# A change to a kernel

A Trainium2 kernel in Tile. Each change is traced through the code before it is run; then its result is given, and at the end why.

## The inputs

From the reference program:

~~~python
D_MODEL = 1024
BATCH = 1
SEQ = 512
DEPTH = 1
ATTN_HEADS = D_MODEL // 256
ATTN_HEAD_DIM = 64
ATTN_V_DIM = 2 * ATTN_HEAD_DIM
ATTN_QK_WIDTH = ATTN_HEADS * 2 * ATTN_HEAD_DIM
ATTN_V_WIDTH = ATTN_HEADS * ATTN_V_DIM
Q_BLOCK = 128
NEG_INF = -1e30
REL_BUCKETS = 32
REL_MAX_DISTANCE = 128
SSM_GROUP_CH = 16
SSM_WIDTH = D_MODEL // 2
SSM_GROUPS = SSM_WIDTH // SSM_GROUP_CH
SSM_STATE = 64
SSM_DT_MIN = 1e-3
SSM_DT_MAX = 1e-1
SSM_EIG_MAX_RE = -1e-4
N_BRANCHES = 2
SPLIT_Q = ATTN_QK_WIDTH
SPLIT_K = SPLIT_Q + ATTN_QK_WIDTH
SPLIT_V = SPLIT_K + ATTN_V_WIDTH
SPLIT_U = SPLIT_V + SSM_WIDTH
IN_WIDTH = SPLIT_U + N_BRANCHES * D_MODEL
MOE_GROUPS = 4
MOE_EXPERTS_PER_GROUP = 8
MOE_EXPERTS = MOE_GROUPS * MOE_EXPERTS_PER_GROUP
MOE_TOP_K = 2
MOE_D_FF = D_MODEL // 2
MOE_BLOCK = 256
NORM_EPS = 1e-6
SUBLN_EPS = 1e-5
kernel_name = 'hybrid_diffattn_s5_hiermoe_block'
~~~

The reference program's inputs, by name, type and shape:

~~~text
x: float32 [1, 512, 1024]
c: float32 [1, 1024]
w_ada: float32 [1, 1024, 6144]
b_ada: float32 [1, 6144]
norm1_g: float32 [1, 1024]
w_in: float32 [1, 1024, 4096]
rel_bias: float32 [32, 4]
lambda_q1: float32 [1, 64]
lambda_k1: float32 [1, 64]
lambda_q2: float32 [1, 64]
lambda_k2: float32 [1, 64]
subln_g: float32 [1, 128]
ssm_lambda_re: float32 [1, 32, 64]
ssm_lambda_im: float32 [1, 32, 64]
ssm_log_step: float32 [1, 32]
ssm_b_re: float32 [1, 32, 64, 16]
ssm_b_im: float32 [1, 32, 64, 16]
ssm_c_re: float32 [1, 32, 16, 64]
ssm_c_im: float32 [1, 32, 16, 64]
ssm_d: float32 [1, 32, 16]
w_glu: float32 [1, 512, 1024]
w_proj_attn: float32 [1, 512, 1024]
w_proj_ssm: float32 [1, 512, 1024]
w_out: float32 [1, 1024, 1024]
norm2_g: float32 [1, 1024]
w_router_group: float32 [1, 1024, 4]
b_router_group: float32 [1, 4]
w_router_expert: float32 [1, 4, 1024, 8]
b_router_expert: float32 [1, 4, 8]
w_expert_in: float32 [1, 32, 1024, 1024]
w_expert_out: float32 [1, 32, 512, 1024]
final_g: float32 [1024]
~~~

## The kernel

This version passes the check below. Parts that the changes do not touch are left out, as marked.

~~~python
import math
from contextlib import ExitStack
import concourse.bass as bass
import concourse.tile as tile
from concourse import mybir
from concourse._compat import with_exitstack
F32 = mybir.dt.float32
F32R = mybir.dt.float32r
BF16 = mybir.dt.bfloat16
I32 = mybir.dt.int32
AF = mybir.ActivationFunctionType
OP = mybir.AluOpType
AX = mybir.AxisListType
PSUM = bass.MemoryType.PSUM
DRAM = bass.MemoryType.DRAM
T, D = 512, 1024
KC = D // 128
NT = T // 128
NE = 32
CAP = 64
H = 4
NST = 16
MAGIC = 12582912.0
TWO_PI = 2.0 * math.pi
# ... lines 25 to 28 left out
LAMBDA_INIT = 0.8 - 0.6 * math.exp(-0.3 * 0)
SUBLN_EPS = 1e-5
LN2_HI = 0.693359375
LN2_LO = math.log(2.0) - LN2_HI
NWS = 4
NWH = 4
RING = 17
FREED = [*range(4, 17), 0, 1, 2, 3]
FA, FB = 3, 3
XG = {0: 0, 1: 1, 3: 2, 5: 3}
GIVE = [(), (), (0, ), (1, ), (2, 3), (4, ), (5, ), (6, 7)]
COL = {"c": 0, "bada": 8, "g1": 24, "subg": 32, "lre": 33, "lim": 49, "ls": 65, "dsk": 81, "ident": 85, "sel": 213}
NCOL = 217
CST = {"iota": 0, "ustr": 512, "tri": 640, "tri4": 704, "i64": 720, "tok": 784, "m32": 792}
NCST = 824
def _ap(t, off, pat):
    a = t[:] if not isinstance(t, bass.AP) else t
    return bass.AP(tensor=a.tensor, offset=a.offset + off, ap=pat)
@with_exitstack
def hybrid_block(ctx: ExitStack, tc: tile.TileContext, x, cols, cst, ada_a, ada_b, b_rows, bc_rows, lamv, relb,
                 onehot, units, rw, rb, bpad, cpad, w_ein, w_eout, out, dbg=None):
    nc = tc.nc
    V, S, G, TE = nc.vector, nc.scalar, nc.gpsimd, nc.tensor
    dbg = dbg or {}
    def dump(name, t):
        if name in dbg:
            nc.sync.dma_start(dbg[name], t)
    per = ctx.enter_context(tc.tile_pool(name="per", bufs=1))
    psum = ctx.enter_context(tc.tile_pool(name="psum", bufs=1, space=PSUM))
    dram = ctx.enter_context(tc.tile_pool(name="dram", bufs=1, space=DRAM))
    def bank(i, shape=(128, 512), name=None):
        return psum.tile(list(shape), F32, tag=f"b{i}", name=name or f"bank{i}")
    p1 = ExitStack()
    late = p1.enter_context(tc.tile_pool(name="late", bufs=1))
    split = p1.enter_context(tc.tile_pool(name="split", bufs=1))
    early = p1.enter_context(tc.tile_pool(name="early", bufs=1))
    mid = p1.enter_context(tc.tile_pool(name="mid", bufs=1))
    def t1(tag, shape, dt=F32, name=None):
        pool = late if tag[:-1] == "tmp" else mid if tag[:-1] in ("BT", "CT", "sgA", "xs") else early
        return pool.tile(list(shape), dt, tag=tag, name=name or tag)
    def tt(o, a, b, op, eng=None):
        return (eng or V).tensor_tensor(o, a, b, op=op)
    def ts(o, a, s1, op0, s2=None, op1=None, eng=None):
        (eng or V).tensor_scalar(o, a, s1, s2, op0=op0, **({"op1": op1} if op1 is not None else {}))
    def stt(o, a, s, b, op0, op1, **k):
        V.scalar_tensor_tensor(o, a, s, b, op0=op0, op1=op1, **k)
    def f32(a):
        return a.bitcast(F32)
    colt = per.tile([128, NCOL], F32, name="colt")
    nc.sync.dma_start(colt, cols)
    xs = [per.tile([128, D], F32, name=f"X{i}", tag=f"X{i}") for i in range(NT)]
    for i in range(NT):
        nc.sync.dma_start(xs[i], x[i * 128:(i + 1) * 128, :])
    cstt = per.tile([128, NCST], F32, name="cstt")
# ... lines 83 to 85 left out
    def col(name, n=1, off=0):
        return colt[:, COL[name] + off:COL[name] + off + n]
    def const(name, v, dt=F32, shape=(128, 1)):
        t = per.tile(list(shape), dt, name=name)
        V.memset(t, v)
        return t
    eps6 = const("eps6", 1e-6)
    halfpi = const("halfpi", math.pi / 2)
    NU = 52
    wu, wst, gate1 = {}, {}, []
    def load(u):
        if u not in wst:
            wst[u] = mid.tile([128, 1024], F32, tag="WS", bufs=NWS, name=f"ws{u}")
            nc.sync.dma_start(wst[u], units[u])
    def unit(u):
# ... lines 101 to 107 left out
        hi = split.tile([128, 1024], F32R, tag="WH", bufs=NWH, name=f"wh{u}")
        lo = split.tile([128, 1024], F32R, tag="WL", bufs=NWH, name=f"wl{u}")
# ... lines 110 to 113 left out
    def ahead(u):
        for v in range(u, min(u + 2, NU)):
            unit(v)
    def blk(b, n=1):
        if b % 8 == 0:
            ahead(b // 8)
        hi, lo = unit(b // 8)[(b % 8) // 4]
        o = 128 * (b % 4)
        return hi[:, o:o + 128 * n], lo[:, o:o + 128 * n]
    def mm3(o, w, xx, start, stop, w_first=True):
        wh, wl = w
        xh, xl = xx
        prs = ((wh, xh), (wh, xl), (wl, xh))
        for i, (a, b) in enumerate(prs):
            if not w_first:
                a, b = b, a
            TE.matmul(o, a, b, start=start and i == 0, stop=stop and i == 2)
    def mm3x(o, st, mv, start, stop):
        (sh, sl), (mh, ml) = st, mv
        for i, (a, b) in enumerate(((sh, mh), (sh, ml), (sl, mh))):
            TE.matmul(o, a, b, start=start and i == 0, stop=stop and i == 2)
    cact = early.tile([128, KC], F32, name="cact")
    S.activation(cact, col("c", 8), AF.Silu)
    c32 = early.tile([128, KC, 32], F32, name="c32")
    V.tensor_copy(c32, cact[:, :, None].to_broadcast([128, KC, 32]))
    def sl(t, i):
        return t[:, i]
    def pair(shape=(128, 2, 512), name="pair"):
        return psum.tile(list(shape), F32, tag="b23", name=name)
    def two(i, name):
        if i == 0:
            return [bank(0, name=name), bank(1, name=name)]
        t = pair(name=name)
        return [t[:, 0], t[:, 1]]
    prm = early.tile([128, 32, NST], F32, name="prm")
    names = ("lr", "st", "mag", "ang", "k", "r", "ar", "sn", "cs", "are", "aim", "fh", "fl", "f4h", "f4l", "den", "nr",
             "cor", "coi", "t0", "t1", "mag4", "c1i", "c2r", "c2i", "c3r", "c3i", "c4r", "c4i")
    P_ = {n: prm[:, i] for i, n in enumerate(names)}
    lre, lim, lst = col("lre", NST), col("lim", NST), col("ls", NST)
    ki = early.tile([128, NST], I32, name="ki")
    def exp_(o, v, k, r):
        ts(r, v, -87.0, OP.max, 88.0, OP.min)
        ts(k, r, 1.0 / math.log(2.0), OP.mult, MAGIC, OP.add)
        ts(k, k, -MAGIC, OP.add)
        stt(r, k, -LN2_HI, r, OP.mult, OP.add)
        stt(r, k, -LN2_LO, r, OP.mult, OP.add)
        ts(o, r, 1.0 / 5040, OP.mult)
        for f in (720, 120, 24, 6, 2, 1):
            stt(o, o, 1.0 / f, r, OP.add, OP.mult)
        ts(ki, k, 127.0, OP.add)
        ts(ki, ki, 23, OP.logical_shift_left)
        stt(o, o, 1.0, ki.bitcast(F32), OP.add, OP.mult)
    def params_a():
        p = P_
        ts(p["lr"], lre, -1e-4, OP.min)
        exp_(p["st"], lst, p["k"], p["t1"])
        tt(p["t0"], p["lr"], p["st"], OP.mult)
        exp_(p["mag"], p["t0"], p["k"], p["t1"])
        tt(p["ang"], lim, p["st"], OP.mult)
# ... lines 173 to 218 left out
    def w32(a, t0, n):
        return a[:, t0:t0 + n, None].to_broadcast([128, n, 32])
    def rsqrt(o, v, tmp):
        ts(o.bitcast(I32), v.bitcast(I32), -0.5, OP.mult, 1597463007.0, OP.add)
        for _ in range(3):
            stt(tmp, o, -0.5, v, OP.mult, OP.mult)
            tt(tmp, tmp, o, OP.mult)
            stt(o, tmp, 1.5, o, OP.add, OP.mult)
    st4 = per.tile([128, 4, NT], F32, name="st4")
# ... lines 228 to 236 left out
    tx = [late.tile([128, 512], F32, tag="mag", bufs=2, name="tx") for i in range(2)]
    BE = [[], []]
    CA = [[t1(f"{a}T{i}", [128, NST // 2, 4, 32], name="CA") for i in range(2)] for a in "BC"]
    G_ = []
    def cmul(o_re, o_im, a_re, a_im, b_re, b_im, tmp):
        tt(o_re, a_re, b_re, OP.mult)
        tt(tmp, a_im, b_im, OP.mult)
        tt(o_re, o_re, tmp, OP.subtract)
        tt(o_im, a_re, b_im, OP.mult)
        tt(tmp, a_im, b_re, OP.mult)
        tt(o_im, o_im, tmp, OP.add)
    def load_bc():
        nc.sync.dma_start(bp, bpad)
    def powers(o, src_, key, m, q, half, tmp):
        t0, n = NST // 2 * half, NST // 2
        a, b = (w32(P_[f"{key}{m}{w}"], t0, n) for w in "ri")
        x_, y_ = (src_[:, ri].rearrange("p (t h) -> p t h", h=32)[:, t0:t0 + n] for ri in range(2))
        cmul(o[0][:, :, q], o[1][:, :, q], a, b, x_, y_, tmp.rearrange("p (t h) -> p t h", h=32)[:, :n])
    def setup_b(half):
        for tg in (("gate2", "xs1"), ("X2", "X3"))[half]:
            pool = mid if tg == "xs1" else per
            BE[half].append(pool.tile([128, NST // 2, 4, 32], F32, tag=tg, name="BE"))
        for q in range(4):
            powers(BE[half], bp, "k", 3 - q, q, half, tx[0])
    def setup_c():
        c0 = per.tile([128, 2, 512], F32, tag="X1", name="c0")
        nc.sync.dma_start(c0, cpad)
        ts(c0[:, 1], c0[:, 1], -1.0, OP.mult)
        return c0
    def setup_g(c0, half):
# ... lines 267 to 275 left out
        gt = late.tile([128, 2, 128], F32, tag="mag", bufs=2, name="gt")
# ... lines 277 to 282 left out
        for c in range(2):
            i = 2 * half + c
            g = per.tile([128, 4, 4, 32], F32, tag=("P0", "rt")[c], name="G") if half else t1(f"v{2 + c}", [128, 4, 4, 32], name="G")
# ... lines 286 to 291 left out
    def bT(a, c):
        return a[:, 4 * c:4 * c + 4][:, :, None].to_broadcast([128, 4, 128])
# ... lines 294 to 309 left out
    hh, hl = (per.tile([128, KC, T], F32R, tag=a, name=a) for a in ("hh", "hl"))
    def hT(k):
        return hh[:, k], hl[:, k]
    ADA_TAGS = [["sgA0", "sgA1", "xs0", "xs1"], [("k0", "k1"), ("k2", "k3"), ("v0", "v1"), ("v2", "v3")],
# ... lines 314 to 339 left out
    gsc = early.tile([128, 4, 2, 2], F32, name="gsc")
    def mod_quarter(cc):
# ... lines 342 to 348 left out
        row = early.tile([128, 128], F32, tag="mrow", name="mrow")
# ... lines 350 to 357 left out
    def xpose_x(k):
        xTp[k] = bank(7, name="xT")
        for i in range(NT):
            TE.transpose(xTp[k][:, i * 128:(i + 1) * 128], xs[i][:, k * 128:(k + 1) * 128], ident)
    def make_h(k):
        g = gsc[:, k // 2, 0, k % 2:k % 2 + 1]
        s_ = gsc[:, k // 2, 1, k % 2:k % 2 + 1]
        hf = late.tile([128, T], F32, tag="hf", bufs=2, name="hf")
        S.activation(hT(k)[0], xTp[k], AF.Identity, scale=g, bias=s_)
        S.activation(hf, xTp[k], AF.Identity, scale=g, bias=s_)
        tt(hT(k)[1], hf, f32(hT(k)[0]), OP.subtract)
    acc = two(0, "acc0") + two(1, "acc2") + [bank(m, name=f"acc{m}") for m in (4, 5)]
    def group0(k):
        for m in range(6):
            mm3(acc[m], blk(6 * k + m), hT(k), k == 0, k == KC - 1)
# ... lines 373 to 385 left out
    setup_b(0)
    table(0)
    setup_b(1)
    uT = []
    for c in range(4):
        t = t1(f"u{c}", [128, T])
        S.copy(t, acc[c])
        uT.append(t)
    qT, kT, vt = [None] * 4, [None] * 4, [None] * 4
    def q_evac(h, ps):
        qT[h] = t1(f"q{h}", [128, T])
        S.activation(qT[h], ps, AF.Copy, scale=0.125)
    q_evac(0, acc[4])
    q_evac(1, acc[5])
    dump("u", uT[0])
    dump("q", qT[0])
    flip = [0]
    def abank(name="acc"):
        flip[0] ^= 1
        return bank(flip[0], name=name)
    def in_chunk(b0):
        ps = abank()
        for k in range(KC):
            mm3(ps, blk(b0 + k), hT(k), k == 0, k == KC - 1)
            tick()
        return ps
    def do_qk(m):
        ps = in_chunk(48 + 8 * m)
        if m < 2:
            q_evac(2 + m, ps)
        else:
            kT[m - 2] = t1(f"k{m - 2}", [128, T], name=f"kT{m - 2}")
            S.copy(kT[m - 2], ps)
    def do_v():
        ps = [bank(b, name="vps") for b in (0, 1, 5, 6)]
        for k in range(KC):
            xh, xl = hT(k)
            vw = blk(96 + 4 * k, 4)
            for i in range(NT):
                tk = slice(i * 128, (i + 1) * 128)
                mm3x(ps[i], (xh[:, tk], xl[:, tk]), vw, k == 0, k == KC - 1)
                tick()
        for i in range(NT):
            vt[i] = t1(f"v{i}", [128, T], name=f"vt{i}")
            S.copy(vt[i], ps[i])
    SGS = ["BT0", "BT1", "CT0", "CT1"]
    SGA = ["sgA0", "sgA1", "xs0", "xs1"]
    thA, thS = [None] * 4, [None] * 4
    def gate_steps(br, m):
        lst_, tg = ((thA, SGA[m // 2]), (thS, SGS[m // 2]))[br]
        ps = abank()
        for k in range(KC):
            mm3(ps, blk(128 + 64 * br + 8 * m + k), hT(k), k == 0, k == KC - 1)
            yield
        if m % 2 == 0:
            lst_[m // 2] = t1(tg, [128, 2, T], name=f"th{br}{m}")
        S.activation(lst_[m // 2][:, m % 2], ps, AF.Tanh, scale=0.5)
    ygh, ygl = [None] * 4, [None] * 4
    U, W, c0 = {}, {}, setup_c()
    def ssm_in(c):
        U[c] = t1(f"v{c % 2}", [128, 4, 128], name="us")
        for j in range(4):
            for q in range(4):
                S.copy(U[c][32 * q:32 * q + 32, j], uT[c][32 * j:32 * j + 32, q::4])
        W[c] = t1("AD0", [128, 2, 4, 128], name="W")
        ps = pair((128, 2, 4, 128), "bt")
        for ri in range(2):
            for j in range(4):
                b = BE[c // 2][ri][:, 4 * (c % 2) + j].rearrange("p q h -> p (q h)")
                TE.transpose(ps[:, ri, j], b, ident)
            S.copy(W[c][:, ri], ps[:, ri])
    def ssm_rotate(c):
        z = per.tile([128, 2, 4, 128], F32, tag="X0", name="z")
        bu = pair((128, 2, 4, 128), "bu")
        for ri in range(2):
            for j in range(4):
                TE.matmul(bu[:, ri, j], W[c][:, ri, j], U[c][:, j], start=True, stop=True)
        m12 = t1("tmp0", [128, 2, 4, 128], name="m12")
        m34 = t1("tmp1", [128, 2, 4, 128], name="m34")
        cs, sn = cosT[c], sinT[c]
        tt(m12[:, 0], bu[:, 0], cs, OP.mult)
        tt(m34[:, 1], bu[:, 0], sn, OP.mult)
        tt(m12[:, 1], bu[:, 1], sn, OP.mult)
        tt(m34[:, 0], bu[:, 1], cs, OP.mult)
        tt(z[:, 0], m12[:, 0], m12[:, 1], OP.add)
        tt(z[:, 1], m34[:, 0], m34[:, 1], OP.subtract)
        return z
    def ssm_scan(c, z):
        mg = late.tile([128, 4, 128], F32, tag="mag", bufs=2, name="mag")
        V.tensor_copy(mg, bT(P_["mag4"], c))
        V.memset(mg[:, :, 0:1], 0.0)
        mgf = mg.rearrange("p j b -> p (j b)")
        for ri in range(2):
            v = z[:, ri].rearrange("p j b -> p (j b)")
            V.tensor_tensor_scan(v, mgf, v, 0.0, op0=OP.mult, op1=OP.add)
    def ssm_back(c, z):
        x_ = t1("xs0", [128, 2, 4, 128], name="xri")
        V.memset(x_[:, :, :, 0:1], 0.0)
        m12 = t1("tmp0", [128, 2, 4, 128], name="m12")
        m34 = t1("tmp1", [128, 2, 4, 128], name="m34")
        cs, sn = cosT[c], sinT[c]
        tt(m12[:, 0], z[:, 0], cs, OP.mult)
        tt(m12[:, 1], z[:, 1], sn, OP.mult)
        tt(m34[:, 0], z[:, 1], cs, OP.mult)
        tt(m34[:, 1], z[:, 0], sn, OP.mult)
        for ri, m, op in ((0, m12, OP.subtract), (1, m34, OP.add)):
            tt(x_[:, ri, :, 1:128], m[:, 0, :, 0:127], m[:, 1, :, 0:127], op)
        return x_
    def ssm_y(c, x_):
        yp = bank(4, (128, 4, 128), "yp")
        for j in range(4):
            for ri in range(2):
                TE.matmul(yp[:, j], CA[c // 2][ri][:, 4 * (c % 2) + j].rearrange("p q h -> p (q h)"), x_[:, ri, j], start=ri == 0,
                          stop=False)
            TE.matmul(yp[:, j], G_[c][:, j].rearrange("p q h -> p (q h)"), U[c][:, j], start=False, stop=True)
        f = late.tile([128, T], F32, tag="hf", bufs=2, name="yf")
        for j in range(4):
            for p in range(4):
                S.activation(f[32 * j:32 * j + 32, p::4], yp[32 * p:32 * p + 32, j], AF.Gelu_apprx_tanh)
        ygh[c] = t1(f"u{c}", [128, T], F32R, name=f"ygh{c}")
        ygl[c] = t1(f"cos{c}", [128, T], F32R, name=f"ygl{c}")
        S.copy(ygh[c], f)
        tt(ygl[c], f, f32(ygh[c]), OP.subtract)
    def ssm_steps():
        z, x_ = None, None
        ssm_in(0)
        for c in range(4):
            z = ssm_rotate(c)
            if c + 1 < 4:
                ssm_in(c + 1)
            yield
            ssm_scan(c, z)
            yield
            if c:
                ssm_y(c - 1, x_)
                bias_load(c - 1)
                yield
            x_ = ssm_back(c, z)
            yield
            if c == 0:
                for p in range(4):
                    for half in range(2):
                        powers(CA[half], c0, "c", p + 1, p, half, tx[1])
                        yield
                for half in range(2):
                    setup_g(c0, half)
                    yield
            if c + 1 < 4:
                table(c + 1)
                yield
        ssm_y(3, x_)
        bias_load(3)
        yield
    mrd = dram.tile([4, D], F32, name="mrd")
    mvb = {}
    AD_TAGS = ["sgA0", "sgA1", "gate2", "X1"]
    def ada_unit(i):
        r, k = i // 8, i % 8
        if k == 0:
            mvb[r] = bank(7, (128, 256), name="mvb")
        tg = AD_TAGS[i % (2 if i < 16 else 4)]
        st = (mid if tg[:3] == "sgA" else per).tile([128, 1024], F32, tag=tg, name="adaw")
        nc.sync.dma_start(st, ada_b[i])
        for j in range(4):
            TE.matmul(mvb[r][32 * j:32 * j + 32], c32[:, k], st[:, 256 * j:256 * j + 256], start=k == 0, stop=k == KC - 1,
                      skip_group_check=True)
        if k == 7:
            mr = early.tile([128, 256], F32, tag="mr", name="mr")
            nc.sync.dma_start(mr, _ap(b_rows, r * D, [[256, 4], [0, 32], [1, 256]]))
            tt(mr, mvb[r], mr, OP.add)
            nc.sync.dma_start(mrd[r:r + 1].rearrange("o (j n) -> (o j) n", j=4), mr[0:128:32])
    oht = mid.tile([33, 640], F32, tag="WS", bufs=NWS, name="oht")
    rbt = early.tile([33, H], F32, name="rbt")
    nc.sync.dma_start(oht, onehot)
    nc.sync.dma_start(rbt, relb)
    lamt = early.tile([128, 4, 64], F32, name="lamt")
    nc.sync.dma_start(lamt, _ap(lamv, 0, [[0, 128], [64, 4], [1, 64]]))
    tv = mid.tile([4, 640], F32, tag="WS", bufs=NWS, name="tv")
    for j in range(2):
        ps = bank(5 + j, (4, 320), "tvp")
        TE.matmul(ps, rbt, oht[:, 320 * j:320 * j + 320], start=True, stop=True)
        S.copy(tv[:, 320 * j:320 * j + 320], ps)
    tvd = dram.tile([4, 640], F32, name="tvd")
    nc.sync.dma_start(tvd, tv)
    bsd = dram.tile([H, 128, T], F32, name="bsd")
    nc.sync.dma_start(bsd, _ap(tvd, 127, [[640, H], [-1, 128], [1, T]]))
    Bt = {}
    def bias_load(h):
        Bt[h] = t1(f"sin{h}", [128, T], name=f"B{h}")
        nc.sync.dma_start(Bt[h], bsd[h])
    lmt = per.tile([128, 8], F32, name="lmt")
    for j in range(2):
        V.tensor_tensor_reduce(lamt[:, 2 * j], lamt[:, 2 * j], lamt[:, 2 * j + 1], 1.0, 0.0, OP.mult, OP.add,
                               lmt[:, j:j + 1])
    S.activation(lmt[:, 2:4], lmt[:, 0:2], AF.Exp)
    stt(lmt[:, 4:5], lmt[:, 2:3], LAMBDA_INIT, lmt[:, 3:4], OP.add, OP.subtract)
    nlam = lmt[:, 5:6]
    ts(nlam, lmt[:, 4:5], -1.0, OP.mult)
    g08 = lmt[:, 6:7]
    ts(g08, col("subg"), 1.0 - LAMBDA_INIT, OP.mult)
    NSTEP, NSSM, NADA = 112,29,84
    steps = ssm_steps()
    done = [0]
    def tick():
        n = done[0]
        done[0] += 1
        if n >= NSTEP:
            return
        if (n + 1) * NSSM // NSTEP > n * NSSM // NSTEP:
            next(steps, None)
        if n < NADA and (n + 1) * 32 // NADA > n * 32 // NADA:
            ada_unit(n * 32 // NADA)
    for m in range(6):
        do_qk(m)
    do_v()
    for m in range(4):
        for _ in gate_steps(0, m):
            tick()
    yah, yal = [None] * 4, [None] * 4
    pps, sms, wTs, pvs, r0s, ofs = {}, {}, {}, {}, {}, {}
    def attn_scores(h, qb):
        if qb == 0:
            r0s[h] = early.tile([128, 5 * NT], F32, tag="r0", bufs=2, name="r0")
        n = 128 * (qb + 1)
        pp = pps[h, qb] = per.tile([128, 2, T], F32, tag=f"X{qb}", name="pp")
        sm = early.tile([128, 8], F32, tag="sm", bufs=4, name="sm")
        ps = two(1, "sc")
        for m in range(2):
            r = slice(64 * m, 64 * m + 64)
            TE.matmul(ps[m][:, :n], qT[h][r, 128 * qb:128 * qb + 128], kT[h][r, :n], start=True, stop=True)
        for m in range(2):
            V.tensor_tensor_reduce(pp[:, m, :n], ps[m][:, :n], Bt[h][:, T - n:], 1.0, -3e38, OP.add, OP.max, sm[:, m:m + 1])
        ts(sm[:, 2:4], sm[:, 0:2], -1.0, OP.mult)
        for m in range(2):
            S.activation(pp[:, m, :n], pp[:, m, :n], AF.Exp, bias=sm[:, 2 + m:3 + m], accum_out=sm[:, 4 + m:5 + m])
        V.reciprocal(sm[:, 6:8], sm[:, 4:6])
        stt(sm[:, 7:8], sm[:, 4:5], sm[:, 7:8], nlam, OP.mult, OP.mult)
        stt(pp[:, 0, :n], pp[:, 1, :n], sm[:, 7:8], pp[:, 0, :n], OP.mult, OP.add)
        sms[h, qb] = sm
    def attn_turn(h, qb):
        tp = bank(7, (128, 4, 128), "wtp")
        for kb in range(qb + 1):
            TE.transpose(tp[:, kb], pps[h, qb][:, 0, 128 * kb:128 * kb + 128], ident)
        wTs[h, qb] = t1(f"tmp{qb % 2}", [128, NT, 128], name="wT")
        S.copy(wTs[h, qb][:, :qb + 1], tp[:, :qb + 1])
    def attn_values(h, qb):
        if qb == 0:
            pvs[h] = bank(4 + h % 2, (128, NT, 128), "pv")
            ofs[h] = late.tile([128, NT, 128], F32, tag="mag", bufs=2, name="of")
        r0 = r0s[h]
        for kb in range(qb + 1):
            TE.matmul(pvs[h][:, qb], wTs[h, qb][:, kb], vt[kb][:, 128 * h:128 * h + 128], start=kb == 0, stop=kb == qb)
        S.activation(ofs[h][:, qb], pvs[h][:, qb], AF.Copy, scale=sms[h, qb][:, 6:7])
        V.tensor_tensor_reduce(scr2, ofs[h][:, qb], ofs[h][:, qb], 1.0, 0.0, OP.mult, OP.add, r0[:, 4 + qb:5 + qb])
    def attn_norm(h):
        r0 = r0s[h]
        ts(r0[:, 4:8], r0[:, 4:8], 1.0 / 128, OP.mult, SUBLN_EPS, OP.add)
        rsqrt(r0[:, 8:12], r0[:, 4:8], r0[:, 12:16])
        for qb in range(NT):
            ts(ofs[h][:, qb], ofs[h][:, qb], r0[:, 8 + qb:9 + qb], OP.mult)
    def attn_out(h):
        tp = bank(6, (128, NT, 128), "otp")
        for qb in range(NT):
            TE.transpose(tp[:, qb], ofs[h][:, qb], ident)
        f = late.tile([128, T], F32, tag="hf", bufs=2, name="of")
        yah[h] = t1(f"q{h}", [128, T], F32R, name=f"yah{h}")
        yal[h] = t1(f"k{h}", [128, T], F32R, name=f"yal{h}")
        tpf = tp.rearrange("p a b -> p (a b)")
        S.activation(yah[h], tpf, AF.Copy, scale=g08)
        ts(f, tpf, g08, OP.mult)
        dump(f"o{h}", f)
        tt(yal[h], f, f32(yah[h]), OP.subtract)
    ysh, ysl = [None] * 4, [None] * 4
    def fill_steps():
        for br, m in [(0, m) for m in range(4, 8)] + [(1, m) for m in range(8)]:
            for _ in gate_steps(br, m):
                yield
        for i in range(4):
            pl, pg = two(i % 2, "plg")
            for o, ps in ((0, pg), (4, pl)):
                for k in range(4):
                    mm3(ps, blk(256 + 8 * i + o + k), (ygh[k], ygl[k]), k == 0, k == 3)
                    yield
                if ps is pg:
                    th = late.tile([128, T], F32, tag="mag", bufs=2, name="thg")
                    S.activation(th, pg, AF.Tanh, scale=0.5)
            f = late.tile([128, T], F32, tag="hf", bufs=2, name="ysf")
            stt(f, th, 1.0, pl, OP.add, OP.mult)
            dump(f"ysf{i}", f)
            ysh[i] = t1(f"v{i}", [128, T], F32R, name=f"ysh{i}")
            ysl[i] = t1(f"sin{i}", [128, T], F32R, name=f"ysl{i}")
            S.copy(ysh[i], f)
            tt(ysl[i], f, f32(ysh[i]), OP.subtract)
    fills = fill_steps()
    def fill(n):
        for _ in range(n):
            next(fills, None)
    scr2 = early.tile([128, 128], F32, name="scr2")
    seq = [(h, qb) for h in range(H) for qb in range(NT)]
    NA = len(seq)
    with tc.manual_schedule(engines={mybir.EngineType.PE}):
        for t in range(NA + 3):
            if 2 <= t < NA + 2:
                attn_values(*seq[t - 2])
                if t % 4 == 1:
                    attn_norm(t // 4 - 1)
            if t < NA:
                attn_scores(*seq[t])
            fill(FA)
            if t == 1:
                for _ in steps:
                    pass
            if 1 <= t < NA + 1:
                attn_turn(*seq[t - 1])
            if t >= 4 and t % 4 == 2:
                attn_out(t // 4 - 1)
            fill(FB)
        for _ in fills:
            pass
    xs = [per.tile([128, D], F32, name=f"x1_{i}", tag=f"X{i}") for i in range(NT)]
    for i in range(NT):
        nc.sync.dma_start(xs[i], x[i * 128:(i + 1) * 128, :])
    gate1.append(t1("tmp0", [128, D], name="gate1"))
    g2s = t1("tmp1", [128, D], name="g2s")
    sh2 = [late.tile([128, T], F32, tag="mag", bufs=2, name=f"sh2{i}") for i in range(2)]
    g2row = mid.tile([128, D], F32, tag="WS", bufs=NWS, name="g2row")
    nc.sync.dma_start(g2row, _ap(bc_rows, 0, [[0, 128], [1, D]]))
    nc.sync.dma_start(gate1[0], _ap(mrd, 0, [[0, 128], [1, D]]))
    for q in range(2):
        nc.sync.dma_start(sh2[q], _ap(mrd, D + T * q, [[0, 128], [1, T]]))
    nc.sync.dma_start(g2s, _ap(mrd, 2 * D, [[0, 128], [1, D]]))
    rows16 = per.tile([16, 128], F32, name="rows16")
    nc.sync.dma_start(rows16[0:8], _ap(mrd, 3 * D, [[128, 8], [1, 128]]))
    nc.sync.dma_start(rows16[8:16], bc_rows[1:2].rearrange("o (j c) -> (o j) c", c=128))
    stt(g2s, g2s, 1.0, g2row, OP.add, OP.mult)
    mh, ml = (per.tile([128, NT, D], F32R, tag=a, name=b) for a, b in (("hh", "mh"), ("hl", "ml")))
    for i in range(4):
        m2s = []
        for m in (2 * i, 2 * i + 1):
            pA, pS = two(m % 2, "pAS")
            for k in range(4):
                mm3(pA, blk(288 + 8 * m + k), (yah[k], yal[k]), k == 0, k == 3)
            for k in range(4):
                mm3(pS, blk(288 + 8 * m + 4 + k), (ysh[k], ysl[k]), k == 0, k == 3)
            a = t1(f"u{m % 2}", [128, T], name="ma")
            b = t1(f"u{2 + m % 2}", [128, T], name="mb")
            m2 = t1(f"cos{m % 4}", [128, T], name="m2")
            stt(a, thA[i][:, m % 2], 1.0, pA, OP.add, OP.mult)
            stt(b, thS[i][:, m % 2], 1.0, pS, OP.add, OP.mult)
            stt(m2, b, 0.5, a, OP.mult, OP.add)
            dump(f"m2_{m}", m2)
            m2s.append(m2)
        for j in range(2):
            cs = slice(256 * i + 128 * j, 256 * i + 128 * j + 128)
            v = m2s[j].rearrange("p (i t) -> p i t", t=128)
            S.activation(mh[:, :, cs], v, AF.Copy, scale=0.5)
            stt(ml[:, :, cs], v, 0.5, f32(mh[:, :, cs]), OP.mult, OP.subtract)
    rwt = late.tile([128, KC, 36], F32, name="rwt")
    nc.sync.dma_start(rwt, rw)
    crow = late.tile([128, 36], F32, name="crow")
    nc.sync.dma_start(crow, _ap(rb, 0, [[0, 128], [1, 36]]))
    ubf = late.tile([128, 128], BF16, name="ubf")
    V.tensor_copy(ubf, cstt[:, CST["ustr"]:CST["ustr"] + 128])
    obf = per.tile([128, 128], BF16, name="obf")
    V.memset(obf, 1.0)
    Msum = [per.tile([128, NE], BF16, name=f"Ms{i}") for i in range(NT)]
    Rm = per.tile([128, NT, NE], F32, name="Rm")
    Cw = per.tile([128, NT, NE], F32, name="Cw")
    cwt = per.tile([128, NT, NE // 2, 6], F32R, name="cwt")
    nx = per.tile([128, NT, 8], F32, name="nx")
    rt, nrt = per.tile([128, 592], F32, tag="rt", name="rt"), [0]
    def part(n, *sh_):
        a = rt[:, nrt[0]:nrt[0] + n]
        nrt[0] += n
        names = "abc"[:len(sh_)]
        return a.rearrange(f"p ({' '.join(names)}) -> p {' '.join(names)}", **dict(zip(names, sh_)))
    La = part(NT * 36, NT, 36)
    rk32 = part(NT * 32, NT, 4, 8)
    oga = part(NT * 4, NT, 4)
    zz = part(8 * NT, 8, NT)
    e4 = part(NT * 4, NT, 4)
    o1, o2 = (part(NT * 32, NT, 32) for _ in range(2))
    Ma = per.tile([128, NT, 4, 8], BF16, name="Ma")
    Ma2 = Ma.rearrange("p t g e -> p t (g e)")
    tri8 = cstt[:, CST["tri"]:CST["tri"] + 64].rearrange("p (i j) -> p i j", j=8)
    tri4 = cstt[:, CST["tri4"]:CST["tri4"] + 16].rearrange("p (i j) -> p i j", j=4)
    h2h, h2l, xg_ = ([None] * NT for _ in range(3))
    def n_(i, j):
        return nx[:, i, j:j + 1]
    def inv_norm(i, s_):
        v, y, t = n_(i, 4), n_(i, 5), n_(i, 6)
        S.activation(t, s_, AF.Sqrt, bias=eps6, scale=1.0 / D)
        ts(v, s_, 1.0 / D, OP.mult, 1e-6, OP.add)
        V.reciprocal(y, t)
        stt(t, y, -0.5, v, OP.mult, OP.mult)
        tt(t, t, y, OP.mult)
        stt(n_(i, 7), t, 1.5, y, OP.add, OP.mult)
        return n_(i, 7)
    def rank_of(rk, v, n, g, tri):
        sh_ = [128, g, n, n]
        d, e = (late.tile(sh_, BF16, tag=f"{a}{n}", name=a) for a in ("gt", "eq"))
# ... lines 787 to 796 left out
    def x1_part(i, c0, n, ps):
# ... lines 798 to 802 left out
        elif c0:
            if i < NT - 1:
                xg_[i] = per.tile([128, D], F32, tag="gate2", name="xg")
# ... lines 806 to 813 left out
    def mtile(k, i):
        ks = slice(128 * k, 128 * k + 128)
        return mh[:, i, ks], ml[:, i, ks]
    turned, nturn, last = {}, [0], []
    def turn(src_, key):
        nturn[0] ^= 1
        tp = bank(7, (128, 4, 128), "h2tp") if nturn[0] else pair((128, 8, 128), "h2tp")
        n = src_.shape[1] // 128
        for k in range(n):
            TE.transpose(tp[:, k], src_[:, 128 * k:128 * k + 128], ident)
        turned[key] = late.tile([128, 4, 128], F32, tag="hf", bufs=2, name="h2T")
        S.copy(turned[key][:, :n], tp[:, :n])
    def logits(lp, key, c0, n, start=True, stop=True):
        for k in range(n // 128):
            TE.matmul(lp, turned[key][:, k], rwt[:, c0 // 128 + k], start=start and k == 0, stop=stop and k == n // 128 - 1,
                      skip_group_check=True)
    P0 = per.tile([128, NT, 2, CAP], F32R, tag="P0", name="P0")
    lp4 = bank(6, (128, NT + 1, 72), "lp4")
    lps = [lp4[:, i, :36] for i in range(NT + 1)]
    def stage_t(i, c0=0, n=T):
        turn(xg_[i][:, c0:c0 + n], (i, c0))
    def stage_l(i, c0=None, n=T):
        L = La[:, i]
# ... lines 837 to 851 left out
        rk4 = late.tile([128, 1, 4], F32, tag="rk4", name="rk4")
# ... lines 853 to 870 left out
    def stage_r(i):
        M = Ma[:, i].rearrange("p g e -> p (g e)")
# ... lines 873 to 886 left out
    def xg_mm(xg, P, i, order=((0, 0), (0, 1), (1, 0), (1, 1))):
        for q, w in order:
            TE.matmul(xg[q], P[:, i].rearrange("p a b -> p (a b)"), (h2h, h2l)[w][i][:, 512 * q:512 * q + 512],
                      start=i == 0 and w == 0, stop=i == NT - 1 and w == 1)
    def weights():
        lg = La[:, :, 0:4]
        def z3(j, n):
            return zz[:, j][:, :, None].to_broadcast([128, NT, n])
# ... lines 895 to 922 left out
    cf = per.tile([128, 1], F32, name="cf")
    ci = per.tile([128, 1], I32, name="ci")
# ... lines 925 to 928 left out
    def stage_x(i):
        xg_mm(xg0, P0, i, ((0, 0), (1, 0), (0, 1), (1, 1)))
# ... lines 931 to 965 left out
    p2 = ctx.enter_context(tc.tile_pool(name="p2", bufs=1, reuse_waits="tile"))
    p2r = ctx.enter_context(tc.tile_pool(name="p2r", bufs=1, reuse_waits="tile"))
    NP = NE // 2
    ring = {}
    nring = [-1]
    def slot(name, n=None, t=F32):
        if n is None:
            n = nring[0] = nring[0] + 1
        return p2r.tile([128, 2, D], t, tag=f"r{FREED[n % RING]}", name=name)
# ... lines 975 to 977 left out
        def rows(p, w, k0, k1):
            for k in range(k0, k1):
                t = slot("w")
                nc.sync.dma_start(t, w[2 * p:2 * p + 2, 128 * k:128 * k + 128].rearrange("e p f -> p e f"))
                ring[p].append(t)
# ... lines 983 to 1004 left out
    def halves(dst, src_):
        n = dst.shape[1] // 2
        last[:] = [e(dst[:, n * j:n * j + n], src_[:, n * j:n * j + n]) for j, e in enumerate((V.tensor_copy, S.copy))]
    def xpose(dst, src_, n, b, fast=False):
        for q in range(0, n, 4):
            tp = bank(b + (q // 4) % 2, (128, 4, 128), "xtp")
            for k in range(4):
                TE.transpose(tp[:, k], src_[:, 128 * (q + k):128 * (q + k) + 128], ident)
            if fast:
                halves(dst[:, q:q + 4], tp)
            else:
                (S.copy if q else V.tensor_copy)(dst[:, q:q + 4], tp)
    def chosen(p):
        if p == 0:
            return P0
        P = p2.tile([128, NT, 2, CAP], F32R, tag="P", name="P")
        tt(P, i64[:, None, None, :].to_broadcast([128, NT, 2, CAP]),
           Rm[:, :, 2 * p:2 * p + 2, None].to_broadcast([128, NT, 2, CAP]), OP.is_equal)
        return P
    def rows_out(xg, fast=False):
        xsb = p2.tile([128, D], F32, tag="xsb", name="xsb")
        for q in range(2):
            if fast:
                halves(xsb[:, 512 * q:512 * q + 512], xg[q])
            else:
                (S.copy if q else V.tensor_copy)(xsb[:, 512 * q:512 * q + 512], xg[q])
        return xsb
    def rows_turn(xsb, fast=False):
        xT = p2.tile([128, KC, 128], F32, tag="xT", name="xT")
        xpose(xT, xsb, KC, 6, fast)
        return xT
    def places(p, P):
# ... lines 1037 to 1039 left out
        ws = p2.tile([128, 8], F32, tag="ws", bufs=3, name="ws")
# ... lines 1041 to 1045 left out
        PT = p2.tile([128, T], F32R, tag="PT", bufs=2, name="PT")
        ts(PT, iota, ws[:, 7:8], OP.is_equal)
        disp[p] = (None, ws, PT)
    def act(hid, a=None):
        if a is None:
            a = p2.tile([128, 512], F32, tag="yf", name="sa")
        S.activation(a, hid[0], AF.Silu)
        tt(a, a, hid[1], OP.mult)
        return a
    def act_turn(a, hT_=None):
        if hT_ is None:
            hT_ = p2.tile([128, 4, 128], F32, tag="hT", name="hT")
        xpose(hT_, a, 4, 7)
        return hT_
    def weigh(p, yb, q, n=512, tiles=None):
        yf, yh, yl = tiles or (p2.tile([128, 512], t, tag=a, name=a)[:, :n]
                               for a, t in (("yf", F32), ("yh", F32R), ("yl", F32R)))
        stt(yf, yb, disp[p][1][:, 6:7], gate2[:, n * q:n * q + n], OP.mult, OP.mult)
        S.copy(yh, yf)
        tt(yl, yf, f32(yh), OP.subtract)
        return yh, yl
    def give(p, y, i, q, b, n=512):
        cs = slice(n * q, n * q + n)
        ps = bank(b, name="cb")[:, :n]
        for w, a in enumerate(y):
            PT = disp[p][2][:, 128 * i:128 * i + 128]
            TE.matmul(ps, PT if len(y) == 2 else f32(PT), a, start=w == 0, stop=w == len(y) - 1)
        tt(xs[i][:, cs], xs[i][:, cs], ps, OP.add)
    def hid_mm(p, hid, xT, k):
        for q in range(2):
            for e in range(2):
                TE.matmul(hid[q][64 * e:64 * e + 64], xT[:, k, 64 * e:64 * e + 64], ring[p][k][:, e, 512 * q:512 * q + 512],
                          start=k == 0, stop=k == KC - 1, skip_group_check=True)
    def yb_mm(p, yb, hT_, f):
        for q in range(2):
            for e in range(2):
                TE.matmul(yb[q][64 * e:64 * e + 64], hT_[:, f, 64 * e:64 * e + 64],
                          ring[p][8 + f][:, e, 512 * q:512 * q + 512], start=f == 0, stop=f == 3,
                          skip_group_check=True)
    def overflow():
        cov = p2.tile([128, NT, NE], F32, tag="P", name="cov")
        ts(cov, Rm, CAP - 1000.0, OP.is_ge)
        tt(cov, cov, Cw, OP.mult)
        covd = dram.tile([NE, 128, NT], F32, name="covd")
        for i in range(NT):
            nc.sync.dma_start(covd[:, :, i].rearrange("e p -> p e"), cov[:, i])
        with tc.For_i(0, NE) as e:
            cv = p2.tile([128, NT], F32, tag="cv", name="cv")
            nc.sync.dma_start(cv, covd[bass.ds(e, 1)].rearrange("e p t -> p (e t)"))
            for i in range(NT):
                xsb = slot("oxs", free[0] + 2)[:, 0]
                tt(xsb, f32(h2h[i]), f32(h2l[i]), OP.add)
                xT = p2.tile([128, KC, 128], F32, tag="xT", name="oxT")
# ... lines 1099 to 1116 left out
                for q in range(2):
                    cs = slice(512 * q, 512 * q + 512)
                    yf = p2.tile([128, 512], F32, tag="yf", name="oyf")
                    stt(yf, yb[q], cv[:, i:i + 1], gate2[:, cs], OP.mult, OP.mult)
                    tt(xs[i][:, cs], xs[i][:, cs], yf, OP.add)
    for i in range(RING):
        p2r.tile([128, 2, D], F32, tag=f"r{i}", name="low")
# ... lines 1124 to 1126 left out
    gate2 = per.tile([128, D], F32, tag="gate2", name="gate2")
    fg = [per.tile([128, 512], F32, tag=a, name="fg") for a in ("P0", "rt")]
    def to_all(dst, r, q):
        ps = bank(6 + q, name="row")
        for j in range(4):
            TE.matmul(ps[:, 128 * j:128 * j + 128], ident[0:16, 8 * r + 4 * q + j:8 * r + 4 * q + j + 1].to_broadcast([16, 128]), rows16,
                      start=True, stop=True, skip_group_check=True)
        S.copy(dst, ps)
    xT = rows_turn(rows_out(xg0, True), True)
    P = P0
    for p in range(NP - 1):
# ... lines 1138 to 1142 left out
        for k in range(KC):
# ... lines 1144 to 1147 left out
            if p == NP - 2 and k in XG:
                if k == 0:
                    P = chosen(p + 1)
# ... lines 1151 to 1155 left out
        if p == 0:
            with tc.issue_after(last[0].ins), tc.issue_after(last[1].ins):
                weights()
                P = chosen(1)
            places(0, P0)
        if p < NP - 2:
            if p:
                P = chosen(p + 1)
# ... lines 1164 to 1214 left out
    def give4(q, i):
        give(NP - 1, ys[q], i, q, 4 + i, 256)
        if q:
            cs = slice(256 * q * (q > 1), 256 * q + 256)
            S.activation(fo[i][:, 1, cs], xs[i][:, cs], AF.Square, accum_out=nx[:, q, i:i + 1])
        if q == 1:
            tt(fo[i][:, 0, :512], xs[i][:, :512], fg[0], OP.mult, eng=G)
# ... lines 1222 to 1246 left out
_INS = []
def _layout(inputs):
# ... lines 1249 to 1251 left out
    L = {}
# ... lines 1253 to 1255 left out
    def colv(v):
        return v.reshape(-1, 128).T
    def states(v):
        return v.reshape(NST, 2, 64).transpose(1, 2, 0).reshape(128, NST)
# ... lines 1260 to 1270 left out
    L["cst"] = np.concatenate([
        np.tile(iot, (128, 1)), np.triu(np.ones((128, 128), f), 1),
        np.tile(np.tril(np.ones((8, 8), f), -1).reshape(1, 64), (128, 1)),
        np.tile(np.tril(np.ones((4, 4), f), -1).reshape(1, 16), (128, 1)), np.tile(iot[:64] - 1000, (128, 1)), tok,
        np.tile(np.eye(32, dtype=f), (4, 1))], 1)
# ... lines 1276 to 1294 left out
    def kblocks(m):
        return [m[:, :, 128 * j:128 * j + 128].transpose(0, 1, 2) for j in range(m.shape[2] // 128)]
# ... lines 1297 to 1301 left out
    def bym(mat):
        for m in range(mat.shape[2] // 128):
            for kc in range(mat.shape[0]):
                blocks.append(mat[kc, :, 128 * m:128 * m + 128])
# ... lines 1306 to 1344 left out
def kernel(**inputs):
    import numpy as np
    import concourse.bacc as bacc
    from concourse.bass_utils import run_bass_kernel_spmd
    arrays = _layout(inputs)
    nc = bacc.Bacc("TRN2", target_bir_lowering=False, num_devices=1, dynamic_dma_scratch_size=1024)
    args = [nc.dram_tensor(k, a.shape, mybir.dt.from_np(a.dtype), kind="ExternalInput").ap() for k, a in arrays.items()]
    o = nc.dram_tensor("out", (T, D), F32, kind="ExternalOutput").ap()
    with tile.TileContext(nc, schedule_with_timeline_sim=True) as tc:
        hybrid_block(tc, *args, o)
    r = run_bass_kernel_spmd(nc, [arrays], core_ids=[0])
    return r.results[0]["out"].reshape(1, T, D)
~~~

## The check

Each version is built for the chip and then run in the instruction-level simulator with its race detector on. The run must end, and the outputs must be finite and agree with the reference within bounds. A version can fail by a data race, a semaphore race, a deadlock, NaN or inf, wrong values, a read of memory that it has not written, or a refusal by the build. The simulator fills memory that was never written with NaN and refuses most reads of bytes that still belong to an earlier tile. Tile gives a tile its slot at its first write; tiles of one tag take their slots in the order in which the code first writes them, while other ready work may be reordered; a deadlock over slots is found when the kernel is built.

## Change 1, to the kernel above

~~~diff
--- before.py
+++ after.py
@@ -583,7 +583,7 @@
     ts(nlam, lmt[:, 4:5], -1.0, OP.mult)
     g08 = lmt[:, 6:7]
     ts(g08, col("subg"), 1.0 - LAMBDA_INIT, OP.mult)
-    NSTEP, NSSM, NADA = 112,29,84
+    NSTEP, NSSM, NADA = 90,29,70
     steps = ssm_steps()
     done = [0]
     def tick():
~~~

### Trace

1. One hunk, one line: `NSTEP, NSSM, NADA = 112,29,84` becomes `90,29,70`. It alters only when `tick()` advances `steps` and calls `ada_unit`. Tags whose interleaving can move include v0-v3, sgA0/sgA1, gate2, X0, X1, u, cos, sin, xs0, tmp, mag, hf, AD0; PSUM tags b23, b4, b7 against b0, b1, b5, b6. No shape, operand or engine changes.

2. Tick supply. `do_qk` gives 6×8 = 48 ticks, `do_v` 8×4 = 32 (total 80), `gate_steps(0, m)` 4×8 = 32 (total 112). Both new limits, 90 and 70, are below 112, so neither schedule is cut short.

3. Generator count. c=0 yields rotate, scan, back, 8 `powers`, 2 `setup_g`, table: 14. c=1 and c=2 yield 5 each, c=3 yields 4, then one after `ssm_y(3, x_)`: 29. The floor of n·29/90 rises by at most one per tick; its 29th rise is at n=89. All SSM code is traced, and the later `for _ in steps: pass` has nothing left, as before.

4. Ada count. `n * 32 // NADA` at each rise runs 0, 1, ... 31; unit 0 comes at n=2, unit 31 at n=69 (70·32/70 = 32). Each unit runs once and in order, so `start=k == 0` and the k==7 store to `mrd` stay paired. All four `mrd` rows are written before the later reads.

5. Tag gate2. Does unit 18 (`AD_TAGS[18 % 4]`) take it while `BE[0][0]` still has readers to come? `ssm_in(0)` and `ssm_in(1)` both lie before the first yield, step 1. `setup_g` is partly left out; it might read BE. Step 12 falls at n=37 (38·29/90 = 12.2), step 13 at n=40. Unit 18 falls at n=41 (42·32/70 = 19.2). Every possible reader is traced first. The old numbers put step 13 at n=50 and unit 18 at n=49, so the new order is stricter.

6. Tag X1. `c0` is read by `powers` (steps 4-11) and `setup_g` (12, 13, n=40). Unit 19 first writes X1 at n=43 (44·32/70 = 20.1). The reads precede it. The margin is three ticks, and it closes.

7. Bank 7. `mvb[2]` opens with unit 16 at n=37, after step 12 of the same tick, because `next(steps, None)` stands first; step 13 follows at n=40. If `setup_g` took bank 7 while `mvb[2]` was open, unit 19 waiting for `c0` would close a cycle. Under the old numbers unit 16 was at n=44 with both `setup_g` calls after it (46, 50), so that cycle would have stood there too, and that version built. The printed SSM code uses b23 and b4 only.

8. Tags v0/v1. `do_v` ends at tick 80 and writes `vt[i]` into `v{i}`. By then 80·29/90 = 25 steps are traced (20 before). U[3] was first written in step 20, so the tag order U2→vt0 and U3→vt1 holds. Readers still to come: `ssm_y(2)` at step 27 (n=83) and `ssm_y(3)` at step 29 (n=89). Can the wait form a cycle? The vt copies wait for those reads, and banks 0/1 wait for the copies, so `gate_steps` matmuls wait. `ssm_y` needs `x_`, b4, CA, G, U, hf, u and cos, none produced by a gate chunk or a vt copy. PE is scheduled freely here, since `manual_schedule` begins later, so the ready SSM matmuls go ahead. It closes.

9. Tags v2/v3 hold G_[0] and G_[1], last read in steps 17 and 22, both now before tick 80. vt[2] and vt[3] meet an earlier release.

10. sgA0/sgA1. Unit 31 comes at n=69; thA[0] writes sgA0 after the first gate chunk, at tick 88. The holders before the ticks came from `load_ada` (left out), ahead of unit 0 in both versions.

11. xs0 goes from `ssm_back(3)` (step 28) to thA[2], written by m=4 in the fills. X0 and X1 pass to `pp` only in attention. tmp, mag, hf, cos, sin, u and AD0 in this region are used by the SSM generator alone, whose inner order is unchanged. `table` lies in left-out lines; its place among SSM steps does not move.

12. Memory order: the dependencies come from tile accesses, and no manual wait depends on a constant. The Trainium skill's PSUM page warns of two engines in one bank and quadrant; bank 7 keeps one live tile at a time, so the earlier ada units add no new sharing.

13. Weighing: the riskiest new access is unit 19's DMA into X1 at n=43, closed by step 13 at n=40. The pace is faster, every count completes and no wait turns into a cycle. The forecast is a pass, with slight doubt from the left-out lines of `setup_g` and `table`.

Verdict before the run: it passes the check (chance of passing: 92 in 100).

### Result

The version passed the check.

## Why change 1 passed

A near version deadlocked:

~~~text
DeadlockException: Deadlock detected!
Tile th02_1926 (needed by I-2041, InstActivation from kernel.py::442) is waiting for a slot of tag 'sgA1' of pool 'mid' (bufs=1); all of that tag's slots are held by adaw_1843.
Tile adaw_1815 (needed by I-1816, InstDMACopy from kernel.py::548) is waiting for a slot of tag 'sgA0' of pool 'mid' (bufs=1); all of that tag's slots are held by th00_1787.
Tile acc_2059 (needed by I-2066, InstMatmult from kernel.py::130) is waiting for a slot of tag 'b1' of pool 'psum' (bufs=1); all of that tag's slots are held by acc_1856.
[cut]
~~~

From that version to this one:

~~~diff
--- before.py
+++ after.py
@@ -584,5 +584,5 @@
     g08 = lmt[:, 6:7]
     ts(g08, col("subg"), 1.0 - LAMBDA_INIT, OP.mult)
-    NSTEP, NSSM, NADA = 112,29,100
+    NSTEP, NSSM, NADA = 90,29,70
     steps = ssm_steps()
     done = [0]
~~~

The spot where the near version breaks is tag `sgA0`, which has one slot. `AD_TAGS` gives it to every fourth late ada unit, last unit 28, and `thA[0]` (`SGA[0]`) takes it after the first gate chunk, once ticks n=80 to 87 have run. `thA[0]` is read only in the closing merge, by `stt(a, thA[i][:, m % 2], ...)`, after attention.

With `NADA` 70, unit 28 falls at n=63 and unit 29 (`sgA1`) at n=65. The passing kernel's 84 gave n=76 and n=78. Every unit is traced before the gate tile takes the slot.

With 100 in the near version, unit 28 falls at n=90, after `thA[0]`. The message agrees: `adaw_1815` waits for `sgA0`, held by `th00_1787`. Unit 29, at n=93, likely is `adaw_1843`, holding `sgA1` while `th02_1926` waits. The list is cut. Its third printed line likely gives one way back: `acc_1856` is the gate sum that `th02_1926` is to be made from, so it keeps `b1`, and `acc_2059`, a gate chunk of the fills among attention's matmuls, waits for that bank. Likely a cycle closes through bank 7 too: unfinished `mvb[3]` holds it, `attn_turn` needs it, and the merge that frees `th00` needs attention.

The deciding rule comes from the check's text and the message: tiles of a tag take the slot in code order, and a slot deadlock is found at build. `NSTEP` differs between the two versions as well, but the passing kernel also had 112, so `NADA` alone parts that kernel from the near version. `NSSM` is 29 in both versions, and the SSM order closes as the trace counts.

On a chip. No chip run of this version is shown, and a pass in the simulator leaves that open.

The trace in hindsight. Step 10 decided it: unit 31 at n=69, before `thA[0]` takes `sgA0` after n=87. It rests partly on `load_ada`, left out, for the earlier holders, and it does not follow `sgA1` to `thA[1]`. The recount of the step and unit ticks agrees with the code. Step 13 ranked X1 as the riskiest access; the near run shows `sgA0` as the place where a later pace breaks. The pass settles, for the build and simulator, the doubts about the left-out `setup_g` and `table`.

To carry over. When a constant moves the tick at which a rotating one-slot tag is used, compute the last use's tick and compare it with the tick at which a long-lived tile takes the same tag.
